# Rework of the tail: earlier adds of the half-tile sums, reordered final PSUM accumulation, and statistics of the last layer norm

A Trainium2 kernel in Tile, reviewed for correctness before it was run.

## The reference

~~~python
import math
import jax, jax.numpy as jnp
from jax import lax
import numpy as np
D_MODEL = 1024
BATCH = 1
SEQ = 512
DEPTH = 1
HEAD_DIM = 64
ROPE_DIM = HEAD_DIM // 4
ROPE_THETA = 500000.0
Q_BLOCK = 128
A_HEADS = 8
A_KV_RANK = 256
A_TOPK_MAX = 256
IDX_HEADS = 8
IDX_DIM = 32
IDX_ROPE = IDX_DIM // 4
B_PATTERNS = ((128, 1), (512, 4), (2048, 16))
B_HEADS_PER_GROUP = 4
B_HEADS = B_HEADS_PER_GROUP * len(B_PATTERNS)
N_EXPERTS = 64
TOP_K = 8
N_GROUPS = 8
TOPK_GROUPS = 4
D_EXPERT = 256
D_SHARED = 256
ROUTED_SCALE = 2.5
MOE_BLOCK = 128
ALPHA = (2.0 * DEPTH) ** 0.25
BETA = (8.0 * DEPTH) ** -0.25
LN_EPS = 1e-5
RMS_EPS = 1e-6
IN_SIZES = (A_HEADS * HEAD_DIM, A_KV_RANK, ROPE_DIM, IDX_HEADS * IDX_DIM, IDX_DIM, IDX_HEADS,
            B_HEADS * HEAD_DIM, B_HEADS * HEAD_DIM, B_HEADS * HEAD_DIM, D_MODEL, D_MODEL)
IN_TOTAL = sum(IN_SIZES)
V_COL_BLOCK = 8
kernel_name = 'hybrid_dsa_dilated_moe_deepnorm'
def layer_norm(x, g, b):
    xf = x.astype(jnp.float32)
    mu = jnp.mean(xf, -1, keepdims=True)
    var = jnp.mean(jnp.square(xf - mu), -1, keepdims=True)
    y = (xf - mu) * lax.rsqrt(var + LN_EPS) * g.astype(jnp.float32) + b.astype(jnp.float32)
    return y.astype(x.dtype)
def rms_norm(x, g):
    xf = x.astype(jnp.float32)
    y = xf * lax.rsqrt(jnp.mean(jnp.square(xf), -1, keepdims=True) + RMS_EPS) * g.astype(jnp.float32)
    return y.astype(x.dtype)
def rope(x, pos):
    dim = x.shape[-1]
    inv = ROPE_THETA ** (-jnp.arange(0, dim, 2, dtype=jnp.float32) / dim)
    ang = pos.astype(jnp.float32)[:, :, None] * inv
    cos = jnp.cos(ang)[:, :, None, :]
    sin = jnp.sin(ang)[:, :, None, :]
    xf = x.astype(jnp.float32)
    x1, x2 = xf[..., :dim // 2], xf[..., dim // 2:]
    return jnp.concatenate([x1 * cos - x2 * sin, x2 * cos + x1 * sin], -1).astype(x.dtype)
def partial_rope(x, pos, rot):
    return jnp.concatenate([rope(x[..., :rot], pos), x[..., rot:]], -1)
def to_blocks(x):
    b, s = x.shape[:2]
    return jnp.moveaxis(x.reshape(b, s // Q_BLOCK, Q_BLOCK, *x.shape[2:]), 1, 0)
def from_blocks(x):
    y = jnp.moveaxis(x, 0, 1)
    return y.reshape(y.shape[0], y.shape[1] * y.shape[2], *y.shape[3:])
def dsa_mixer(q_a, ckv, k_rope, iq, ik, iw, w_uk, w_uv):
    s_len = q_a.shape[1]
    n_sel = min(A_TOPK_MAX, s_len // 4)
    scale = HEAD_DIM ** -0.5
    key_pos = jnp.arange(s_len)
    def block(args):
        qb, iqb, iwb, start = args
        tq = start + jnp.arange(Q_BLOCK)
        causal = key_pos[None, :] <= tq[:, None]
        s = jnp.einsum('bthd,bsd->bths', iqb, ik)
        score = jnp.einsum('bths,bth->bts', jax.nn.relu(s), iwb).astype(jnp.float32)
        score = jnp.where(causal[None], score, -jnp.inf)
        _, idx = lax.top_k(score, n_sel)
        valid = idx <= tq[None, :, None]
        c_sel = jax.vmap(lambda c, i: c[i])(ckv, idx)
        r_sel = jax.vmap(lambda r, i: r[i])(k_rope, idx)
        q_lat = jnp.einsum('bthd,rhd->bthr', qb[..., ROPE_DIM:], w_uk)
        logits = (jnp.einsum('bthr,btkr->bthk', q_lat, c_sel)
                  + jnp.einsum('bthd,btkd->bthk', qb[..., :ROPE_DIM], r_sel)).astype(jnp.float32) * scale
        logits = jnp.where(valid[:, :, None, :], logits, -jnp.inf)
        p = jax.nn.softmax(logits, axis=-1).astype(c_sel.dtype)
        o_lat = jnp.einsum('bthk,btkr->bthr', p, c_sel)
        return jnp.einsum('bthr,rhd->bthd', o_lat, w_uv)
    starts = jnp.arange(s_len // Q_BLOCK, dtype=jnp.int32) * Q_BLOCK
    out = lax.map(block, (to_blocks(q_a), to_blocks(iq), to_blocks(iw), starts))
    return from_blocks(out)
def dilated_mixer(qb, kb, vb):
    s_len = qb.shape[1]
    scale = HEAD_DIM ** -0.5
    groups = []
    for g, (win, dil) in enumerate(B_PATTERNS):
        hs = slice(g * B_HEADS_PER_GROUP, (g + 1) * B_HEADS_PER_GROUP)
        groups.append((hs, win, dil, kb[:, :, hs], vb[:, :, hs]))
    def block(args):
        q, start = args
        tq = start + jnp.arange(Q_BLOCK)
        outs, lses = [], []
        for hs, win, dil, kg, vg in groups:
            n_keys = win // dil + 1
            kpos = tq[:, None] - dil * jnp.arange(n_keys)[None, :]
            valid = kpos >= 0
            kpos = jnp.maximum(kpos, 0)
            ksel = jnp.take(kg, kpos, axis=1)
            vsel = jnp.take(vg, kpos, axis=1)
            l = jnp.einsum('bthd,btjhd->bthj', q[:, :, hs], ksel).astype(jnp.float32) * scale
            l = jnp.where(valid[None, :, None, :], l, -jnp.inf)
            m = jnp.max(l, -1, keepdims=True)
            e = jnp.exp(l - m)
            den = jnp.sum(e, -1)
            o = jnp.einsum('bthj,btjhd->bthd', e, vsel.astype(jnp.float32)) / den[..., None]
            outs.append(o)
            lses.append(m[..., 0] + jnp.log(den))
        wts = jax.nn.softmax(jnp.stack(lses), axis=0)
        return jnp.sum(wts[..., None] * jnp.stack(outs), axis=0).astype(q.dtype)
    starts = jnp.arange(s_len // Q_BLOCK, dtype=jnp.int32) * Q_BLOCK
    return from_blocks(lax.map(block, (to_blocks(qb), starts)))
def routed_experts(hf, top_idx, top_w, w1_e, w3_e, w2_e):
    n_tok, d = hf.shape
    n_asg = n_tok * TOP_K
    flat_e = top_idx.reshape(-1).astype(jnp.int32)
    flat_t = jnp.repeat(jnp.arange(n_tok, dtype=jnp.int32), TOP_K)
    flat_w = top_w.reshape(-1)
    order = jnp.argsort(flat_e)
    se, st, sw = flat_e[order], flat_t[order], flat_w[order]
    counts = jnp.bincount(flat_e, length=N_EXPERTS)
    padded = (counts + MOE_BLOCK - 1) // MOE_BLOCK * MOE_BLOCK
    start = jnp.cumsum(counts) - counts
    pend = jnp.cumsum(padded)
    pstart = pend - padded
    dest = pstart[se] + (jnp.arange(n_asg) - start[se])
    n_rows = n_asg + N_EXPERTS * MOE_BLOCK
    n_blk = n_rows // MOE_BLOCK
    row_t = jnp.full((n_rows,), n_tok, jnp.int32).at[dest].set(st)
    row_w = jnp.zeros((n_rows,), hf.dtype).at[dest].set(sw.astype(hf.dtype))
    blk_e = jnp.minimum(jnp.searchsorted(pend, jnp.arange(n_blk) * MOE_BLOCK, side='right'), N_EXPERTS - 1)
    x_pad = jnp.concatenate([hf, jnp.zeros((1, d), hf.dtype)], 0)
    def step(acc, inp):
        t, w, e = inp
        xb = x_pad[t]
        hb = jax.nn.silu(xb @ w1_e[e]) * (xb @ w3_e[e])
        return acc.at[t].add((hb @ w2_e[e]) * w[:, None]), None
    acc, _ = lax.scan(step, jnp.zeros((n_tok + 1, d), hf.dtype),
                      (row_t.reshape(n_blk, MOE_BLOCK), row_w.reshape(n_blk, MOE_BLOCK), blk_e))
    return acc[:n_tok]
def moe(h, w_router, router_bias, w1_e, w3_e, w2_e, ws1, ws3, ws2):
    b, s, d = h.shape
    hf = h.reshape(-1, d)
    n_tok = hf.shape[0]
    scores = jax.nn.sigmoid((hf @ w_router).astype(jnp.float32))
    biased = scores + router_bias.astype(jnp.float32)
    grp = biased.reshape(n_tok, N_GROUPS, N_EXPERTS // N_GROUPS)
    grp_score = jnp.sum(lax.top_k(grp, 2)[0], -1)
    _, gidx = lax.top_k(grp_score, TOPK_GROUPS)
    gmask = jnp.any(gidx[..., None] == jnp.arange(N_GROUPS), axis=1)
    emask = jnp.repeat(gmask, N_EXPERTS // N_GROUPS, axis=1)
    _, top_idx = lax.top_k(jnp.where(emask, biased, -jnp.inf), TOP_K)
    top_s = jnp.take_along_axis(scores, top_idx, axis=1)
    top_w = top_s / jnp.sum(top_s, -1, keepdims=True) * ROUTED_SCALE
    routed = routed_experts(hf, top_idx, top_w, w1_e, w3_e, w2_e)
    shared = (jax.nn.silu(hf @ ws1) * (hf @ ws3)) @ ws2
    return (routed + shared).reshape(b, s, d)
def hybrid_layer(x, positions, w_in, b_gate, g_kv, w_uk, w_uv, w_branch_a, w_branch_b, w_o,
                 ln1_g, ln1_b, w_router, router_bias, w1_e, w3_e, w2_e, ws1, ws3, ws2, ln2_g, ln2_b):
    b, s, d = x.shape
    proj = x @ w_in
    splits = np.cumsum(IN_SIZES)[:-1].tolist()
    aq, ckv, akr, iq, ik, iw, bq, bk, bv, ga, gb = jnp.split(proj, splits, axis=-1)
    g_a = jax.nn.sigmoid(ga + b_gate[:d])
    g_b = jax.nn.sigmoid(gb + b_gate[d:])
    aq = partial_rope(aq.reshape(b, s, A_HEADS, HEAD_DIM), positions, ROPE_DIM)
    ckv = rms_norm(ckv, g_kv)
    akr = rope(akr[:, :, None, :], positions)[:, :, 0]
    iq = partial_rope(iq.reshape(b, s, IDX_HEADS, IDX_DIM), positions, IDX_ROPE)
    ik = partial_rope(ik[:, :, None, :], positions, IDX_ROPE)[:, :, 0]
    iw = iw * (IDX_HEADS * IDX_DIM) ** -0.5
    a_out = dsa_mixer(aq, ckv, akr, iq, ik, iw, w_uk, w_uv).reshape(b, s, A_HEADS * HEAD_DIM)
    bq = partial_rope(bq.reshape(b, s, B_HEADS, HEAD_DIM), positions, ROPE_DIM)
    bk = partial_rope(bk.reshape(b, s, B_HEADS, HEAD_DIM), positions, ROPE_DIM)
    bv = bv.reshape(b, s, B_HEADS, HEAD_DIM)
    b_out = dilated_mixer(bq, bk, bv).reshape(b, s, B_HEADS_PER_GROUP * HEAD_DIM)
    mix = (g_a * (a_out @ w_branch_a) + g_b * (b_out @ w_branch_b)) @ w_o
    h = layer_norm(ALPHA * x + mix, ln1_g, ln1_b)
    ffn = moe(h, w_router, router_bias, w1_e, w3_e, w2_e, ws1, ws3, ws2)
    return layer_norm(ALPHA * h + ffn, ln2_g, ln2_b)
def setup_inputs(seed: int = 0) -> dict:
    key = jax.random.key(seed)
    ks = jax.random.split(key, 24)
    f32 = jnp.float32
    L, D = DEPTH, D_MODEL
    def nrm(k, shape, scale):
        return jax.random.normal(k, shape, f32) * scale
    x = jax.random.normal(ks[0], (BATCH, SEQ, D), f32)
    offset = jax.random.randint(ks[1], (BATCH, 1), 0, 4096, dtype=jnp.int32)
    positions = offset + jnp.arange(SEQ, dtype=jnp.int32)[None, :]
    col_scale = jnp.concatenate([jnp.full((n,), BETA if i == V_COL_BLOCK else 1.0, f32)
                                 for i, n in enumerate(IN_SIZES)])
    w_in = nrm(ks[2], (L, D, IN_TOTAL), D ** -0.5) * col_scale
    b_gate = nrm(ks[3], (L, 2 * D), 0.02)
    g_kv = 1.0 + nrm(ks[4], (L, A_KV_RANK), 0.02)
    w_uk = nrm(ks[5], (L, A_KV_RANK, A_HEADS, HEAD_DIM - ROPE_DIM), A_KV_RANK ** -0.5)
    w_uv = nrm(ks[6], (L, A_KV_RANK, A_HEADS, HEAD_DIM), BETA * A_KV_RANK ** -0.5)
    w_branch_a = nrm(ks[7], (L, A_HEADS * HEAD_DIM, D), BETA * (A_HEADS * HEAD_DIM) ** -0.5)
    w_branch_b = nrm(ks[8], (L, B_HEADS_PER_GROUP * HEAD_DIM, D), BETA * (B_HEADS_PER_GROUP * HEAD_DIM) ** -0.5)
    w_o = nrm(ks[9], (L, D, D), BETA * D ** -0.5)
    ln1_g = 1.0 + nrm(ks[10], (L, D), 0.02)
    ln1_b = nrm(ks[11], (L, D), 0.02)
    w_router = nrm(ks[12], (L, D, N_EXPERTS), D ** -0.5)
    router_bias = nrm(ks[13], (L, N_EXPERTS), 0.01)
    w1_e = nrm(ks[14], (L, N_EXPERTS, D, D_EXPERT), BETA * D ** -0.5)
    w3_e = nrm(ks[15], (L, N_EXPERTS, D, D_EXPERT), BETA * D ** -0.5)
    w2_e = nrm(ks[16], (L, N_EXPERTS, D_EXPERT, D), BETA * D_EXPERT ** -0.5)
    ws1 = nrm(ks[17], (L, D, D_SHARED), BETA * D ** -0.5)
    ws3 = nrm(ks[18], (L, D, D_SHARED), BETA * D ** -0.5)
    ws2 = nrm(ks[19], (L, D_SHARED, D), BETA * D_SHARED ** -0.5)
    ln2_g = 1.0 + nrm(ks[20], (L, D), 0.02)
    ln2_b = nrm(ks[21], (L, D), 0.02)
    return {'x': x, 'positions': positions, 'w_in': w_in, 'b_gate': b_gate, 'g_kv': g_kv,
            'w_uk': w_uk, 'w_uv': w_uv, 'w_branch_a': w_branch_a, 'w_branch_b': w_branch_b,
            'w_o': w_o, 'ln1_g': ln1_g, 'ln1_b': ln1_b, 'w_router': w_router,
            'router_bias': router_bias, 'w1_e': w1_e, 'w3_e': w3_e, 'w2_e': w2_e,
            'ws1': ws1, 'ws3': ws3, 'ws2': ws2, 'ln2_g': ln2_g, 'ln2_b': ln2_b}
def reference(x, positions, w_in, b_gate, g_kv, w_uk, w_uv, w_branch_a, w_branch_b, w_o,
              ln1_g, ln1_b, w_router, router_bias, w1_e, w3_e, w2_e, ws1, ws3, ws2, ln2_g, ln2_b):
    h = x
    for l in range(DEPTH):
        h = hybrid_layer(h, positions, w_in[l], b_gate[l], g_kv[l], w_uk[l], w_uv[l],
                         w_branch_a[l], w_branch_b[l], w_o[l], ln1_g[l], ln1_b[l],
                         w_router[l], router_bias[l], w1_e[l], w3_e[l], w2_e[l],
                         ws1[l], ws3[l], ws2[l], ln2_g[l], ln2_b[l])
    return h
_drawn_inputs = setup_inputs
def setup_inputs(seed=0):
    import zlib
    import numpy as np
    out = dict(_drawn_inputs(seed))
    spreads = {}
    factors = {'b_gate': 8.0,
     'g_kv': 8.0,
     'w_uk': 3.266,
     'w_branch_b': 3.103,
     'ln2_g': 2.951,
     'ln2_b': 2.748}
    for name, (base, spread) in spreads.items():
        noise = np.random.default_rng([zlib.crc32(name.encode()), seed]).standard_normal(out[name].shape)
        drawn = base * np.exp(spread * noise) if base else spread * noise
        out[name] = __import__('jax').numpy.asarray(drawn.astype(out[name].dtype))
    for name, factor in factors.items():
        out[name] = (out[name] * factor).astype(out[name].dtype)
    return out
~~~

## The kernel before

This version passed the check below.

Parts that the change does not touch are left out, as marked.

~~~python
import math
from contextlib import ExitStack
import numpy as np
import concourse.bass as bass
import concourse.tile as tile
from concourse import mybir
F32 = mybir.dt.float32
F32R = mybir.dt.float32r
BF16 = mybir.dt.bfloat16
I32 = mybir.dt.int32
AF = mybir.ActivationFunctionType
OP = mybir.AluOpType
AX = mybir.AxisListType
PSUM = bass.MemoryType.PSUM
DRAM = bass.MemoryType.DRAM
S, D = 512, 1024
NE = 64
N_STAT = 4
N_HALF = 6
R_HALF = 36
N_SOLO = N_HALF
N_BOTH = (NE - N_STAT - N_SOLO - 2 * N_HALF) // 2
N_TURN = N_HALF
N_END = N_BOTH - 3 * N_TURN
Q_B, Q_S, Q_H, Q_W, Q_END = (0, 3, 7), 2, 5, 9, N_STAT + 9 * N_TURN
C_B, C_S, C_H, C_W, C_END = (0, 2, 5), 1, 3, 6, N_STAT + 6 * N_TURN
N_COL = C_END + N_END
EMPTY = 2048.0
ALPHA = 2.0 ** 0.25
NEG = -1.0e30
FILL = -3.0e38
REPL = -3.4e38
MAGIC = 12582912.0
TWO_PI = 6.283185307179586
# ... lines 35 to 37 left out
PI_LIM = 3.1415925
_C = {}
# ... lines 40 to 44 left out
NCST = _n
NCST1 = _C["ident"][0]
def const_pack():
# ... lines 48 to 77 left out
    put("rq", np.where((np.arange(128) // 64)[None, :] == (np.arange(128) // 64)[:, None], np.tile(rq, 2)[None], -7.0))
# ... lines 79 to 131 left out
def hybrid_layer_kernel(tc, xT, xn, pos, w_idx, w_blk, w_uk, w_uv, w_ab, w_o, w_r, w_s13, w_s2, w_e, ln, b_gate,
# ... lines 133 to 135 left out
    V, A, T, G = nc.vector, nc.scalar, nc.tensor, nc.gpsimd
    mm = T.matmul
    cpool = es.enter_context(tc.tile_pool(name="cpool", bufs=1))
    pages = es.enter_context(tc.tile_pool(name="pages", bufs=16))
    spp = es.enter_context(tc.tile_pool(name="spp", bufs=3))
    xtp = es.enter_context(tc.tile_pool(name="xtp", bufs=2))
    w4 = es.enter_context(tc.tile_pool(name="w4", bufs=2))
    w2 = es.enter_context(tc.tile_pool(name="w2", bufs=7))
    sm = es.enter_context(tc.tile_pool(name="sm", bufs=2))
    ppj = es.enter_context(tc.tile_pool(name="ppj", bufs=4, space=PSUM))
    pss = es.enter_context(tc.tile_pool(name="pss", bufs=2, space=PSUM))
    pst = es.enter_context(tc.tile_pool(name="pst", bufs=1, space=PSUM))
    pso = es.enter_context(tc.tile_pool(name="pso", bufs=1, space=PSUM))
    dpool = es.enter_context(tc.tile_pool(name="dpool", bufs=1, space=DRAM))
    def page(shape, dt=F32, name="pg"):
        return pages.tile([128] + shape, dt, name=name, tag="g")
    def page_x(shape, dt=F32, name="px"):
        return xtp.tile([128] + shape, dt, name=name, tag="x")
    def t4(shape, dt=F32, name="t4"):
        return w4.tile([128] + shape, dt, name=name, tag="a")
    def t2(shape, dt=F32, name="t2"):
        return w2.tile([128] + shape, dt, name=name, tag="a")
    def small(shape, name, dt=F32, bufs=2):
        return sm.tile([128] + shape, dt, name=name, tag=name, bufs=bufs)
    def pj(name="pj"):
        return ppj.tile([128, 512], F32, name=name, tag="pj")
    def ps_s(name="ps_s"):
        return pss.tile([128, 512], F32, name=name, tag="s")
    def ps_t(dt=F32, n=512, name="ps_t"):
        return pst.tile([128, n], dt, name=name, tag="t")
    def ps_o(name="ps_o"):
        return pso.tile([128, 512], F32, name=name, tag="o")
# ... lines 168 to 191 left out
    c_all = cpool.tile([128, NCST - NCST1], F32, name="c_all")
# ... lines 193 to 195 left out
    tok_b = cpool.tile([128, 4, 2], BF16, name="tok_b")
    pos_i = cpool.tile([128, 8], I32, name="pos_i")
    bgh = cpool.tile([128, 16], F32, name="bgh")
    gkv = cpool.tile([128, 2], F32, name="gkv")
    rb = cpool.tile([128, NE], F32, name="rb")
# ... lines 201 to 204 left out
    identr = cpool.tile([128, 128], F32R, name="identr")
    identb = cpool.tile([128, 128], BF16, name="identb")
    ut_b = cpool.tile([128, 128], BF16, name="ut_b")
    ones_b = cpool.tile([128, 128], BF16, name="ones_b")
# ... lines 209 to 222 left out
    def work_tile(shape, dt, name):
        tag, bufs = sp_tags[0]
        sp_tags.append(sp_tags.pop(0))
        return spp.tile([128] + shape, dt, name=name, tag=tag, bufs=bufs)
    def parts(sp, a):
        return [sp[:, i].rearrange("p (a b) -> p a b", a=a) for i in range(2)]
    def split(raw, n, name="sp", eng=None, own=False):
        sp = page([2, n], F32R, name=name) if own else work_tile([2, n], F32R, name)
        hi, lo = parts(sp, raw.shape[1])
# ... lines 232 to 234 left out
    SPLITS, LOADS = 2, 4
# ... lines 236 to 275 left out
    def mm3(o_, ah, al, bh, bl, start, stop):
        mm(o_, lhsT=ah, rhs=bh, start=start, stop=False)
        mm(o_, lhsT=ah, rhs=bl, start=False, stop=False)
        mm(o_, lhsT=al, rhs=bh, start=False, stop=stop)
    late = []
    def flush():
        if late:
            next(late.pop(0), None)
    def block(N, prod, done):
        ps = [pj() for _ in range(4)]
        new = []
        kt = 0
# ... lines 288 to 310 left out
    cs = cpool.tile([128, 2, 8, 8], F32, name="cs")
    csi = cpool.tile([128, 2, 4, 4], F32, name="csi")
# ... lines 313 to 341 left out
    def rsqrt(v, n, name):
# ... lines 343 to 347 left out
        for it in range(3):
            V.tensor_tensor(q_, r_, r_, op=OP.mult)
            V.tensor_tensor(q_, q_, v, op=OP.mult)
            V.tensor_scalar(q_, q_, -0.5, 1.5, op0=OP.mult, op1=OP.add)
            n_ = small([n], name + f"_n{it}")
            V.tensor_tensor(n_, r_, q_, op=OP.mult)
            r_ = n_
        return r_
    def rsqrt1(v, name):
# ... lines 357 to 362 left out
        for it in range(3):
            q_ = small([1], name + f"_q{it}")
            V.scalar_tensor_tensor(q_, r_, vh, r_, op0=OP.mult, op1=OP.mult)
            n_ = small([1], name + f"_n{it}")
            V.scalar_tensor_tensor(n_, q_, 1.5, r_, op0=OP.add, op1=OP.mult)
            r_ = n_
        return r_
    iqT = [page_x([4, 512], F32R, name=f"iqT{i}") for i in range(2)]
    iw_sb = cpool.tile([128, 4, 8], F32, name="iw_sb")
# ... lines 372 to 376 left out
    def idx_post():
        for c in range(4):
# ... lines 379 to 397 left out
            for h2 in range(2):
                pt = ps_t(F32R) if h2 else pso.tile([128, 512], F32R, name="ps_o", tag="o")
# ... lines 400 to 404 left out
            pt = pso.tile([128, 512], F32R, name="ps_o", tag="o")
            T.transpose(pt[:, :128], stk.rearrange("p a b d -> p (a b d)"), identr)
            A.copy(ikT[:, c * 128:(c + 1) * 128], pt[:, :128])
            pt = ps_t()
            T.transpose(pt[:, :128], ap_, ident)
            A.copy(akrT[:, c * 128:(c + 1) * 128], pt[:, :128])
            yield
    selb = {0: C("cb")}
    def scores():
        sc23 = t4([1024], name="score")
        for c in (1, 2, 3):
# ... lines 416 to 418 left out
            for h in range(8):
                p_ = ps_s()
                mm(p_[:, :n], lhsT=iqT[h // 4][:, h % 4, c * 128:(c + 1) * 128], rhs=ikT[:, :n], start=True,
                   stop=True)
                rl = t2([512], name="rl")
                A.activation(rl[:, :n], p_[:, :n], AF.Relu)
# ... lines 425 to 451 left out
    def ckv_norm():
# ... lines 453 to 459 left out
        for r in range(2):
            pt = ps_o() if r else ps_t()
            for c in range(4):
                T.transpose(pt[:, c * 128:(c + 1) * 128], ckr[:, c, r * 128:(r + 1) * 128], ident)
            A.activation(ckT[:, 0, r], pt, AF.Copy, scale=gkv[:, r:r + 1])
            V.scalar_tensor_tensor(ckT[:, 1, r], pt, gkv[:, r:r + 1], ckT[:, 0, r], op0=OP.mult, op1=OP.subtract)
            yield
    def qk_done(dst, off):
        def f(c, ps):
# ... lines 469 to 474 left out
            for j in range(4):
                T.transpose(pt[:, j * 128:(j + 1) * 128], qt[:, 2 * j:2 * j + 2].rearrange("p h d -> p (h d)"),
                            ident)
            A.copy(dst[:, :, c * 128:(c + 1) * 128], pt.rearrange("p (j q) -> p j q", j=4))
            yield
# ... lines 480 to 482 left out
    def uk_pieces():
        def load(uraw=[]):
            if not uraw:
                uraw.append(page([2, 2, 512], name="uraw"))
                nc.sync.dma_start(uraw[0][:, 0], w_uk)
# ... lines 488 to 490 left out
    def ukuv():
        _, uh, ul = take()
        for j in range(4):
            p_ = pj()
            js = slice(j * 128, (j + 1) * 128)
            for r in range(2):
# ... lines 497 to 501 left out
        for c in range(4):
            p_ = pj()
            cc = slice(c * 128, (c + 1) * 128)
            for r in range(2):
# ... lines 506 to 533 left out
    def transpose_pair(aw, n):
        if n <= 256:
            pt = ps_t()
            for hh in range(2):
                for k in range(n // 128):
                    o_ = hh * n + k * 128
                    T.transpose(pt[:, o_:o_ + 128], aw[:, hh, k * 128:(k + 1) * 128], ident)
            A.copy(aw[:, 2, :2 * n], pt[:, :2 * n])
            yield
            return
        for hh in range(2):
            pt = ps_t()
            for k in range(n // 128):
                T.transpose(pt[:, k * 128:(k + 1) * 128], aw[:, hh, k * 128:(k + 1) * 128], ident)
            (V.tensor_copy if hh else A.copy)(aw[:, 2 + hh, :n], pt[:, :n])
            if hh == 0:
# ... lines 550 to 552 left out
    def att_tile():
        return spp.tile([128, 4, 512], F32, name="aw", tag="aw", bufs=2)
    def bursts(jobs, fill, nf, beside=None):
        one = two = None
        for job in jobs + [None, None]:
            for g in (one, two):
                if g is not None:
                    next(g, None)
            if job is not None:
                next(job)
            if one is not None:
                next(one, None)
            one, two = job, one
            for _ in range(nf(job)):
                next(fill, None)
                if beside is not None:
                    next(beside, None)
    HALF = [slice(0, 64), slice(64, 128)]
    aoT = [None, None]
    def sparse_jobs():
        aoT[:] = [page([4, 512], F32R, name=f"aoT{i}") for i in range(2)]
        po = {}
        def job(c, j):
# ... lines 576 to 579 left out
            for a in range(0, n, 256):
                w_ = slice(a, min(a + 256, n))
                for hh, pr in enumerate(HALF):
                    mm(ps[hh][:, w_], lhsT=aqT[pr, j, c * 128:(c + 1) * 128], rhs=akT[pr, j, w_], start=True, stop=True)
            aw = att_tile()
            mx = [small([1], "mx", bufs=4) for _ in range(2)]
            den = [small([1], "den", bufs=4) for _ in range(2)]
            softmax_rows(ps, n, selb[c], mx, den, aw)
            for hh in range(2):
                L = aw[:, hh, :n]
# ... lines 590 to 597 left out
            for k in range(c + 1):
                for hh, pr in enumerate(HALF):
                    h = 2 * j + hh
                    mm(po[c][pr, j * 128:(j + 1) * 128], lhsT=av[:, k, h * 64:(h + 1) * 64],
                       rhs=rows_of(aw, hh, n)[:, k * 128:(k + 1) * 128], start=(k == 0), stop=(k == c))
            if j == 3:
# ... lines 604 to 606 left out
    st0 = cpool.tile([128, 4, 2, 4], F32, name="st0")
    st1 = cpool.tile([128, 4, 2, 4], F32, name="st1")
    stn = cpool.tile([128, 4, 2, 4], F32, name="stn")
    boT = [None]
    ods = []
    def dilated_jobs(grp):
        if not ods:
            ods.append(page_x([2, 2, 512], name="od"))
        od = ods[0]
        stt_ = (st0, st1)[grp]
        po = {}
        def job(c, j):
            cc = slice(c * 128, (c + 1) * 128)
            ps = [ps_s(), ps_s()]
            if grp == 0:
# ... lines 622 to 625 left out
                for hh, pr in enumerate(HALF):
                    mm(ps[hh][:, :n], lhsT=bqk0[pr, j, cc], rhs=bqk0[pr, 2 + j, k0:k0 + n], start=True, stop=True)
            else:
                bq12, bk12 = dst["bq12"], dst["bk12"]
                n, bias = 256, C("dp")
                for g in range(2):
                    for hh, pr in enumerate(HALF):
                        mm(ps[hh][:, g * 128:(g + 1) * 128], lhsT=bq12[pr, 2 * g + j, cc],
                           rhs=bk12[pr, 2 * g + j, cc], start=True, stop=True)
            aw = att_tile()
            hs = [slice(2 * j + hh, 2 * j + hh + 1) for hh in range(2)]
# ... lines 637 to 643 left out
            for k in range(nk):
                for hh, pr in enumerate(HALF):
# ... lines 646 to 648 left out
                    else:
                        v_ = dst["bv12"][:, c, (4 * k + h) * 64:(4 * k + h + 1) * 64]
                    mm(po[c][pr, j * 128:(j + 1) * 128], lhsT=v_, rhs=rows_of(aw, hh, n)[:, k * 128:(k + 1) * 128],
                       start=(k == 0), stop=(k == nk - 1))
            if j == 1:
                A.copy(od[:, grp, :, cc], po[c][:, :256].rearrange("p (j q) -> p j q", j=2))
        return [job(c, j) for c in range(4) for j in range(2)]
    def dilated_join():
        od = ods[0]
        std = dpool.tile([S, 8], F32, name="std")
# ... lines 659 to 674 left out
        for j in range(2):
            pw = []
            for g in range(2):
                p_ = ps_s()
                for c in range(4):
                    wx = t2([2, 64], name="wx")
                    V.tensor_copy(wx, wgt[:, g, c, 2 * j:2 * j + 2].unsqueeze(2).broadcast_to([128, 2, 64]))
                    T.transpose(p_[:, c * 128:(c + 1) * 128], wx.rearrange("p a b -> p (a b)"), ident)
                pw.append(p_)
            bo = t2([512], name="bo")
# ... lines 685 to 692 left out
    accD = dpool.tile([2 * S, D], F32, name="accD")
# ... lines 694 to 701 left out
    def branches(b, sab):
        g_ = gt[b]
        hl = sab[b]
        for d in range(2):
# ... lines 706 to 710 left out
            for k in range(2):
                mm3(pb, hl[1][0][:, k, ds_], hl[1][1][:, k, ds_], boT[0][:, 0, k], boT[0][:, 1, k], k == 0, k == 1)
            if d == 0 and b < 3:
                sab.append(ab_load(b + 1))
            ga, gb = g_[:, d], g_[:, 2 + d]
# ... lines 716 to 833 left out
    pos1 = cpool.tile([128, 4, N_COL], F32, name="pos1")
    pos0 = cpool.tile([128, 4, N_STAT], F32, name="pos0")
    hD = dpool.tile([S, D], F32, name="hD")
    HQ = 1
    HV = 1
    YG = 0
    hz = [h_sb[1 - c // 2][:, c % 2] for c in range(4)]
    OST = (1,2,5,8)
    GA = 2
    FL = (1,4,1,4,1)
# ... lines 844 to 851 left out
    def wo_tile(c):
        ct = slice(c % 2 * 128, c % 2 * 128 + 128)
        ps = [pj() for _ in range(2)]
        src = wo_pieces() if c == 0 else iter(wo_sp)
        for half, k, (hi, lo) in src:
# ... lines 857 to 869 left out
    xsel = cpool.tile([128, 4, 4, NE], BF16, name="xsel")
    def route(c):
        cc = slice(c * 128, (c + 1) * 128)
        pl = ps_s()
        for kt in range(8):
            mm(pl[:, :NE], lhsT=hT[c // 2][:, c % 2, kt], rhs=wr_sb[:, kt], start=(kt == 0), stop=(kt == 7))
        yield
        rt = t2([4, NE], name="rt")
# ... lines 878 to 909 left out
    def h_rows(c):
# ... lines 911 to 915 left out
        for q in range(2):
            pt = ps_t() if q == 0 else ps_o()
            for k in range(4):
                kk_ = 4 * q + k
                T.transpose(pt[:, k * 128:(k + 1) * 128], hz[c][:, kk_ * 128:(kk_ + 1) * 128], ident)
            dst_ = hT[c // 2][:, c % 2, 4 * q:4 * q + 4].rearrange("p k t -> p (k t)")
            if q and c == 3 and HV:
                V.tensor_copy(dst_, pt)
            else:
# ... lines 925 to 935 left out
    def places(dst_, selx, n):
        pp = ps_o()
        for c in range(4):
            for c2 in range(c + 1):
                mm(pp[:, c * n:(c + 1) * n], lhsT=(ut_b if c2 == c else ones_b), rhs=selx[:, c2], start=(c2 == 0),
                   stop=(c2 == c))
        V.tensor_tensor(dst_, pp[:, :4 * n].rearrange("p (c e) -> p c e", c=4), selx, op=OP.mult)
    tws = cpool.tile([128, 4, N_STAT, 3], BF16, name="tws")
# ... lines 944 to 950 left out
    def slot_mm(oh, qs, tw_):
        pl = ps_o()
        if qs is None or tw_ is not None:
            for c in range(4):
                mm(pl[:, 0:2], lhsT=oh[:, c], rhs=tok_b[:, c], start=(c == 0), stop=(c == 3))
        if tw_ is not None:
            for c in range(4):
                mm(pl[:, 2:2 + 3 * len(qs)], lhsT=oh[:, c],
                   rhs=tw_[:, c, qs[0]:qs[0] + len(qs)].rearrange("p q a -> p (q a)"), start=(c == 0), stop=(c == 3))
        return pl
    rowf, last_rows = [], []
    def slot_rows(pl, half=False):
        lo_ = small([1], "li", bufs=4)
        V.tensor_scalar(lo_, pl[:, 1:2], EMPTY, None, op0=OP.add)
        ii = small([1], "ii", I32, bufs=8)
        V.tensor_tensor(ii, pl[:, 0:1], lo_, op=OP.add)
        rowf[:] = [(pl, lo_)]
        if not half:
            return [ii]
        jj = small([1], "jj", I32, bufs=6)
# ... lines 971 to 976 left out
    def half_weights(pl):
# ... lines 978 to 980 left out
        return wv
    def tile_list(oh, qs, tw_, half=False):
        pl = slot_mm(oh, qs, tw_)
        return [slot_rows(pl, half), half_weights(pl) if half else slot_weights(pl, len(qs))]
    plan = [([q], q, False) for q in range(N_STAT)]
    for m in range(N_TURN):
        q, c = N_STAT + Q_W * m, N_STAT + C_W * m
        b0, b1, b2 = [([q + a, q + a + 1], c + b, False) for a, b in zip(Q_B, C_B)]
        plan += [b0, ([q + Q_S], c + C_S, False), b1, ([q + Q_H, q + Q_H + 1], c + C_H, True), b2]
    plan += [([Q_END + 2 * m, Q_END + 2 * m + 1], C_END + m, False) for m in range(N_END)]
    def qv(t_, a):
        return t_[..., N_STAT + a:Q_END:Q_W]
# ... lines 993 to 1005 left out
    Pm = cpool.tile([128, 128], BF16, name="Pm")
    eid = cpool.tile([1, NE], I32, name="eid")
    tw = cpool.tile([128, 4, NE, 3], BF16, name="tw")
    selq = cpool.tile([128, 4, NE], BF16, name="selq")
    selt = cpool.tile([128, 4, N_COL], BF16, name="selt")
    def order():
# ... lines 1012 to 1014 left out
        for c in range(4):
            mm(pc[:, 0:NE], lhsT=ones_b, rhs=xsel[:, c, 0], start=(c == 0), stop=(c == 3))
        for c in range(4):
            mm(pc[:, NE:NE + 2], lhsT=seld[:, c].rearrange("p a e -> p (a e)"), rhs=ones_b[:, 0:2], start=(c == 0),
               stop=(c == 3))
        cn = small([NE + 2], "cn", bufs=1)
# ... lines 1021 to 1034 left out
        pe = ps_o()
        mm(pe[0:1, 0:NE], lhsT=ecol[0:NE], rhs=Pm[0:NE, 0:NE], start=True, stop=True)
        V.tensor_copy(eid, pe[0:1, 0:NE])
        pt = ps_t(BF16, 1024)
# ... lines 1039 to 1045 left out
        for a in range(2):
            pq = pj()
            for c in range(4):
                mm(pq[:, c * 128:(c + 1) * 128], lhsT=xT_[:, (2 * c + a) * 128:(2 * c + a + 1) * 128], rhs=Pm,
                   start=True, stop=True)
            pv = pq.rearrange("p (c b e) -> p c b e", c=4, b=2)
            if a == 0:
# ... lines 1053 to 1067 left out
    nbi = cpool.tile([1, NE + 1], I32, name="nbi")
    def spill():
        pc = ps_o()
        for c in range(4):
            mm(pc[0:1, 0:N_COL], lhsT=ones_b[:, 0:1], rhs=selt[:, c], start=(c == 0), stop=(c == 3))
        nt = t2([N_COL], name="nt")[0:1]
        V.tensor_scalar(nt, pc[0:1, 0:N_COL], 128.5, None, op0=OP.is_gt)
# ... lines 1075 to 1081 left out
    def gather_rows(ii, xg):
        G.indirect_dma_start(out=xg, out_offset=None, in_=hD[:, :],
                             in_offset=bass.IndirectOffsetOnAxis(ap=ii[:, 0:1], axis=0),
                             bounds_check=S - 1, oob_is_err=False)
        return xg
    def gather(i):
        xgs[i] = gather_rows(lists[i][0][0], xg2[i // 2 % (GA - 1)][:, i % 2])
    def xpose_to(xt, xg, q, parts=True):
        pt = ps_t()
        for k in range(4):
            kk_ = 4 * q + k
            T.transpose(pt[:, k * 128:(k + 1) * 128], xg[:, kk_ * 128:(kk_ + 1) * 128], ident)
        pv = pt.rearrange("p (k t) -> p k t", k=4)
        if parts:
# ... lines 1096 to 1098 left out
    def xpose(i, q):
        parts = not plan[i][2]
        if q == 0:
            xts[i] = page_x([2, 8, 128], F32R, name="xt") if parts else page_x([8, 128], name="xtn")
        xpose_to(xts[i], xgs[i], q, parts)
    def act_si(ph, w_):
# ... lines 1105 to 1107 left out
        return si
    def act_t(si, parts=True):
        pt = ps_o()
        for f in range(2):
            T.transpose(pt[:, f * 128:(f + 1) * 128], si[:, f * 128:(f + 1) * 128], ident)
        pv = pt[:, :256].rearrange("p (f t) -> p f t", f=2)
        if not parts:
            at = t2([2, 128], name="atn")
            A.copy(at, pv)
# ... lines 1117 to 1119 left out
        return at
    def finish(ii, py, half=False):
        y = t4([D], name="y")
        for n in range(2):
            A.copy(y[:, n * 512:(n + 1) * 512], py[n])
        n = 2 * S if half else S
        G.indirect_dma_start(out=accD[0:n, :], out_offset=bass.IndirectOffsetOnAxis(ap=ii[-1][:, 0:1], axis=0),
                             in_=y, in_offset=None, compute_op=OP.add, bounds_check=n - 1, oob_is_err=False)
    sh_si, ysh = {}, {}
    def shared(c):
        cc = slice(c * 128, (c + 1) * 128)
        p_ = pj()
        for kt in range(8):
            mm(p_, lhsT=hT[c // 2][:, c % 2, kt], rhs=s13[kt // 4][:, kt % 4], start=(kt == 0), stop=(kt == 7))
            yield
        si = t2([256], name="si")
# ... lines 1136 to 1138 left out
    def shared_out(c):
        pt = ps_o()
        for f in range(2):
            T.transpose(pt[:, f * 128:(f + 1) * 128], sh_si[c][:, f * 128:(f + 1) * 128], ident)
        at = t2([2, 128], name="ats")
        A.copy(at, pt[:, :256].rearrange("p (f t) -> p f t", f=2))
        yield
        y = ysh[c] = hT[c // 2][:, c % 2].rearrange("p k t -> p (k t)")
        for n in range(2):
            py = pj()
            for f in range(2):
                mm(py, lhsT=at[:, f], rhs=s2[0][:, f, n * 512:(n + 1) * 512], start=(f == 0), stop=(f == 1))
                yield
            A.copy(y[:, n * 512:(n + 1) * 512], py)
# ... lines 1153 to 1166 left out
    LOOK = 2
    SH0, SHE = 30, 3
    OHP = 1
    AHEAD = 4
    units = []
    for i, (qs, _, half) in enumerate(plan):
        units += [(qs, i, True)] if half else [([q], i, False) for q in qs]
    NU = len(units)
    first_of = [u == 0 or units[u - 1][1] != units[u][1] for u in range(NU)]
    last_of = [u == NU - 1 or units[u + 1][1] != units[u][1] for u in range(NU)]
    def prefetch(q_end):
        for qs, _, _ in units:
            if qs[0] not in wts and qs[0] <= q_end:
                if len(qs) == 1:
                    wts[qs[0]] = expert_load(qs[0], None if qs[0] < N_STAT else eid)
# ... lines 1182 to 1188 left out
    WL = ((),(0,),(),(1,),(2,))
    steps = []
    for u in range(NU + 1):
        for p_ in range(4):
            if u < NU:
                steps.append((u, p_))
            if u > 0 and p_ in (2, 3):
                steps.append((u - 1, 2 + p_))
    pieces, lpend = {}, []
    todo = [st_ for st_ in steps if not units[st_[0]][2]]
    todo.reverse()
    def split_next(eng=None):
        u, p_ = st_ = todo.pop()
        q = units[u][0][0]
        if p_ == 0 and eng is None:
            prefetch(q + AHEAD)
        wp = wts[q][p_ // 2].rearrange("p (k n) -> p k n", k=4)
        pieces[st_] = split(wp[:, 2 * (p_ % 2):2 * (p_ % 2) + 2], 1024, eng=eng)
    A.activation(small([1], "warm", bufs=1), ident[:, 0:1], AF.Silu)
    with tc.manual_schedule(engines={mybir.EngineType.PE, mybir.EngineType.SP, mybir.EngineType.Pool}):
        ch = [h_rows(c) for c in range(4)]
        for c in range(4):
            for n, _ in enumerate(wo_tile(c)):
                if c and n in ((0, 5) if c == 3 else (0, 7)):
                    next(ch[c - 1], None)
                elif c > 1 and n in (1, 2, 3):
                    next(ch[c - 2], None)
            for j in WL[c]:
# ... lines 1217 to 1267 left out
    LG = (1,)
    ln2, zs = [], []
    phs, sis, ats, pys = {}, {}, {}, {}
    with tc.manual_schedule():
# ... lines 1272 to 1275 left out
        for n, (u, p_) in enumerate(steps):
# ... lines 1277 to 1280 left out
            if n in (2, 3):
                lists[n - 2] += tile_list(ohs[n - 2], tiles[n - 2], tws)[1:]
            if lpend and p_ == 3:
                j, oh = lpend.pop()
                lists[j] = tile_list(oh, tiles[j], tw, plan[j][2])
                if j == len(tiles) - 1:
                    rf = small([1], "rowf", bufs=1)
                    V.tensor_tensor(rf, rowf[0][0][:, 0:1], rowf[0][1], op=OP.add)
                    last_rows.append(rf)
            if p_ == 0 and first and n and i + GA < len(tiles):
                gather(i + GA)
            j = i + GA + 1
            if first and p_ == 1 + OHP and N_STAT <= j < len(tiles):
                lpend.append((j, one_hot(pos1, plan[j][1], 2 if plan[j][2] else 1)))
            if n == max(OST) + 1:
                spill()
            if n >= SH0 and n % SHE == 0:
                fill_sh(1)
            if n == len(steps) - 8:
                ln2.append(ln_bcast(1, "ln2", nc.sync))
                for c in range(4):
                    zs.append(page([2, D], name="z"))
                    nc.sync.dma_start(zs[c][:, 1], accD[S + c * 128:S + (c + 1) * 128])
            if half and p_ == 0:
                prefetch(qs[1] + AHEAD)
            if p_ == 0 and u - 1 in phs:
                sis[u - 1] = act_si(phs.pop(u - 1), weights_of(u - 1))
            while len(pieces) <= LOOK and todo:
                split_next()
            if not half:
                hi, lo = pieces.pop((u, p_))
            if p_ < 4:
                if p_ == 0:
                    phs[u] = ps_s()
                for r in range(2):
                    k = 2 * p_ + r
                    if half:
                        for q, hs in zip(qs, HALF):
                            w13 = wts[q][k // 4].rearrange("p (k n) -> p k n", k=4)
                            mm(phs[u][hs], lhsT=xts[i][:, k, hs], rhs=w13[:, k % 4], start=(k == 0), stop=(k == 7))
                    else:
                        mm3(phs[u], xts[i][:, 0, k], xts[i][:, 1, k], hi[:, r], lo[:, r], k == 0, k == 7)
            else:
                f = p_ - 4
                if first and f == 0:
                    pys[i] = [pj(), pj()]
                for n_ in range(2):
                    if half:
                        for q, hs in zip(qs, HALF):
                            mm(pys[i][n_][hs], lhsT=ats[u][:, f, hs],
                               rhs=wts[q][2][:, f * D + n_ * 512:f * D + (n_ + 1) * 512], start=(f == 0), stop=(f == 1))
                    else:
                        mm3(pys[i][n_], ats[u][:, 0, f], ats[u][:, 1, f], hi[:, n_], lo[:, n_], first and f == 0,
                            last and f == 1)
                if last and f == 1 and i < len(tiles) - 1:
                    finish(lists[i][0], pys.pop(i), half)
            if p_ == 1 and u - 1 in sis:
                ats[u - 1] = act_t(sis.pop(u - 1), not units[u - 1][2])
            if p_ == 1 and last and i + 1 < len(tiles):
                xpose(i + 1, 0)
            if p_ == 4 and u + 2 < NU and last_of[u + 1]:
                xpose(units[u + 1][1] + 1, 1)
            if n == 2:
                xpose(1, 1)
            if u == NU - 1 and p_ == 3:
                sis[u] = act_si(phs.pop(u), weights_of(u))
                ats[u] = act_t(sis.pop(u), not half)
        for c in range(4):
            V.tensor_tensor(ysh[c], ysh[c], zs[c][:, 1], op=OP.add)
            zs[c] = zs[c][:, 0]
        yb = page([D + 512], name="yb")
        y, back = yb[:, :D], yb[:, D:].rearrange("p (c t) -> p c t", c=4)
        for c in range(4):
            V.tensor_scalar(back[:, c], C("iota1"), last_rows[0], 1.0 - 128.0 * c, op0=OP.subtract, op1=OP.is_equal)
        py = pys.pop(len(tiles) - 1)
        A.copy(y[:, :512], py[0])
        V.tensor_copy(y[:, 512:], py[1])
    def overflow():
        with tc.If(nc.values_load(nbi[0:1, NE:NE + 1], min_val=0, max_val=1) > 0):
            posq = t2([4, NE], name="posq")
            to_positions(posq, pos1)
            for d in range(2):
                V.tensor_scalar(qv(posq, Q_H + d), qv(posq, Q_H + d), 64.0, None, op0=OP.add)
            with tc.For_i(0, NE, 1) as q:
                with tc.If(nc.values_load(nbi[0:1, bass.ds(q, 1)], min_val=0, max_val=1) > 0):
                    w_ = expert_load(q, eid)
                    pc, wc = t2([4, 1], name="pc"), t2([4, 1, 3], BF16, name="wc")
                    V.tensor_copy(pc, posq[:, :, bass.ds(q, 1)])
                    V.tensor_copy(wc, tw[:, :, bass.ds(q, 1)])
                    for b in range(1, 5):
                        pb = t2([4, 1], name="pb")
                        V.tensor_scalar(pb, pc, -128.0 * b, None, op0=OP.add)
                        ii, wv = tile_list(one_hot(pb, 0), [0], wc)
                        xg = page([D], name="xgo")
                        G.memset(xg, 0.0)
                        gather_rows(ii[0], xg)
                        xt = page_x([2, 8, 128], F32R, name="xt")
                        xpose_to(xt, xg, 0)
                        xpose_to(xt, xg, 1)
                        ph = ps_s()
                        for p_ in range(4):
                            hi, lo = split(w_[p_ // 2].rearrange("p (k n) -> p k n", k=4)[:, 2 * (p_ % 2):][:, :2], 1024)
                            for r in range(2):
                                k = 2 * p_ + r
                                mm3(ph, xt[:, 0, k], xt[:, 1, k], hi[:, r], lo[:, r], k == 0, k == 7)
                        at = act_t(act_si(ph, wv[:, 0:1]))
                        py = [pj(), pj()]
                        for f in range(2):
                            hi, lo = split(w_[2].rearrange("p (k n) -> p k n", k=4)[:, 2 * f:2 * f + 2], 1024)
                            for n_ in range(2):
                                mm3(py[n_], at[:, 0, f], at[:, 1, f], hi[:, n_], lo[:, n_], f == 0, f == 1)
                        finish(ii, py)
    overflow()
    with tc.manual_schedule():
        for c in range(4):
            nc.sync.dma_start(zs[c], accD[c * 128:(c + 1) * 128])
            V.tensor_tensor(zs[c], zs[c], ysh[c], op=OP.add)
        zp = {}
        def sums(c):
            zp[c] = [(ps_s if c == 1 else pj)() for _ in range(2)]
            for n_ in range(2):
                mm(zp[c][n_], lhsT=ident, rhs=zs[c][:, n_ * 512:(n_ + 1) * 512], start=True, stop=False)
            for n_ in range(2):
                mm(zp[c][n_], lhsT=back[:, c], rhs=y[:, n_ * 512:(n_ + 1) * 512], start=False, stop=True)
        junk = page([2, 512], name="junk")
        eps = small([1], "eps", bufs=1)
        V.memset(eps, 1e-5)
        A.activation(small([1], "warm2", bufs=1), eps, AF.Sqrt)
        nm, var = {}, {}
        def stats(c):
            nm[c], var[c] = small([1], "nm2", bufs=4), small([1], "var2", bufs=4)
            if c in (1, 2):
                s_ = small([2, 2], "s2")
                for i in range(2):
                    A.activation(junk[:, i], zp[c][i], AF.Copy, accum_out=s_[:, 0, i:i + 1])
                V.tensor_scalar(nm[c], s_[:, 0, 0:1], s_[:, 0, 1:2], -1.0 / D, op0=OP.add, op1=OP.mult)
                for i in range(2):
                    A.activation(junk[:, i], zp[c][i], AF.Square, bias=nm[c], accum_out=s_[:, 1, i:i + 1])
                yield
                V.tensor_scalar(var[c], s_[:, 1, 0:1], s_[:, 1, 1:2], 1.0 / D, op0=OP.add, op1=OP.mult)
                return
            bs, mv = small([2, 6], "bs2"), small([2], "mv2")
            for i in range(2):
                V.bn_stats(bs[:, i], zp[c][i])
            V.bn_aggr(mv, bs)
            yield
            V.tensor_scalar(nm[c], mv[:, 0:1], -1.0, None, op0=OP.mult)
            V.tensor_copy(var[c], mv[:, 1:2])
        for c in range(3):
            sums(c)
        st = stats(0)
        next(st)
        for c in range(4):
            drain(st)
            h_ = [slice(i * 512, (i + 1) * 512) for i in range(2)]
            p_, vh = small([1], "rs_p"), small([1], "rs_v")
            A.activation(p_, var[c], AF.Sqrt, bias=eps)
            V.tensor_scalar(vh, var[c], 1e-5, -0.5, op0=OP.add, op1=OP.mult)
            for i in range(2):
                V.scalar_tensor_tensor(zs[c][:, h_[i]], zp[c][i], nm[c], ln2[0][:, 0, h_[i]], op0=OP.add, op1=OP.mult)
                if i == 0:
                    V.reciprocal(p_, p_)
                    V.scalar_tensor_tensor(vh, p_, vh, p_, op0=OP.mult, op1=OP.mult)
            V.scalar_tensor_tensor(p_, vh, 1.5, p_, op0=OP.add, op1=OP.mult)
            if c == 0:
                sums(3)
            if c < 3:
                st = stats(c + 1)
                next(st)
            V.scalar_tensor_tensor(zs[c], zs[c], p_, ln2[0][:, 1], op0=OP.mult, op1=OP.add)
            nc.sync.dma_start(out[c * 128:(c + 1) * 128], zs[c])
    es.close()
_ORDER = ["xT", "xn", "pos", "w_idx", "w_blk", "w_uk", "w_uv", "w_ab", "w_o", "w_r", "w_s13", "w_s2", "w_e", "ln",
          "b_gate", "g_kv", "rbias", "cst"]
def kernel(**inputs):
    import concourse.bacc as _bacc
    from concourse.bass_utils import run_bass_kernel_spmd as _run
    nc = _bacc.Bacc("TRN2", target_bir_lowering=False, num_devices=1, dynamic_dma_scratch_size=2048)
    packed = pack_inputs(inputs)
    arrays, args = {}, []
    for name in _ORDER:
        a = np.ascontiguousarray(packed[name])
        arrays[f"in_{name}_dram"] = a
        args.append(nc.dram_tensor(f"in_{name}_dram", a.shape, mybir.dt.from_np(a.dtype), kind="ExternalInput").ap())
    args.append(nc.dram_tensor("out_0_dram", (S, D), F32, kind="ExternalOutput").ap())
    with tile.TileContext(nc) as tc:
        hybrid_layer_kernel(tc, *args)
    r = _run(nc, [arrays], core_ids=[0])
    return r.results[0]["out_0_dram"].reshape(1, S, D)
~~~

## The change

The change shortens the critical path after the last expert. The adds of the second half of `accD` into the shared-expert rows move into the last unit's steps. For the first two row blocks the shared rows are accumulated on the tensor engine before the routed rows arrive, instead of being added on the vector engine first. Row blocks 2 and 3 keep the vector add, issued later, and the statistics of block 3 move to the scalar engine to balance the two engines.

~~~diff
--- before.py
+++ after.py
@@ -1333,8 +1333,10 @@
                         mm3(pys[i][n_], ats[u][:, 0, f], ats[u][:, 1, f], hi[:, n_], lo[:, n_], first and f == 0,
                             last and f == 1)
                 if last and f == 1 and i < len(tiles) - 1:
                     finish(lists[i][0], pys.pop(i), half)
+            if u == NU - 1 and p_ < 4:
+                V.tensor_tensor(ysh[p_], ysh[p_], zs[p_][:, 1], op=OP.add)
             if p_ == 1 and u - 1 in sis:
                 ats[u - 1] = act_t(sis.pop(u - 1), not units[u - 1][2])
             if p_ == 1 and last and i + 1 < len(tiles):
                 xpose(i + 1, 0)
@@ -1344,11 +1346,9 @@
                 xpose(1, 1)
             if u == NU - 1 and p_ == 3:
                 sis[u] = act_si(phs.pop(u), weights_of(u))
                 ats[u] = act_t(sis.pop(u), not half)
-        for c in range(4):
-            V.tensor_tensor(ysh[c], ysh[c], zs[c][:, 1], op=OP.add)
-            zs[c] = zs[c][:, 0]
+        zs = [z_[:, 0] for z_ in zs]
         yb = page([D + 512], name="yb")
         y, back = yb[:, :D], yb[:, D:].rearrange("p (c t) -> p c t", c=4)
         for c in range(4):
             V.tensor_scalar(back[:, c], C("iota1"), last_rows[0], 1.0 - 128.0 * c, op0=OP.subtract, op1=OP.is_equal)
@@ -1393,24 +1393,32 @@
     overflow()
     with tc.manual_schedule():
         for c in range(4):
             nc.sync.dma_start(zs[c], accD[c * 128:(c + 1) * 128])
-            V.tensor_tensor(zs[c], zs[c], ysh[c], op=OP.add)
         zp = {}
-        def sums(c):
+        def ahead(c):
             zp[c] = [(ps_s if c == 1 else pj)() for _ in range(2)]
             for n_ in range(2):
-                mm(zp[c][n_], lhsT=ident, rhs=zs[c][:, n_ * 512:(n_ + 1) * 512], start=True, stop=False)
+                mm(zp[c][n_], lhsT=ident, rhs=ysh[c][:, n_ * 512:(n_ + 1) * 512], start=True, stop=False)
+        def sums(c):
+            early = c in zp
+            if not early:
+                zp[c] = [pj() for _ in range(2)]
             for n_ in range(2):
-                mm(zp[c][n_], lhsT=back[:, c], rhs=y[:, n_ * 512:(n_ + 1) * 512], start=False, stop=True)
+                mm(zp[c][n_], lhsT=back[:, c], rhs=y[:, n_ * 512:(n_ + 1) * 512], start=not early, stop=False)
+            for n_ in range(2):
+                mm(zp[c][n_], lhsT=ident, rhs=zs[c][:, n_ * 512:(n_ + 1) * 512], start=False, stop=True)
+        ahead(0)
+        ahead(1)
+        V.tensor_tensor(zs[2], zs[2], ysh[2], op=OP.add)
         junk = page([2, 512], name="junk")
         eps = small([1], "eps", bufs=1)
         V.memset(eps, 1e-5)
         A.activation(small([1], "warm2", bufs=1), eps, AF.Sqrt)
         nm, var = {}, {}
         def stats(c):
             nm[c], var[c] = small([1], "nm2", bufs=4), small([1], "var2", bufs=4)
-            if c in (1, 2):
+            if c:
                 s_ = small([2, 2], "s2")
                 for i in range(2):
                     A.activation(junk[:, i], zp[c][i], AF.Copy, accum_out=s_[:, 0, i:i + 1])
                 V.tensor_scalar(nm[c], s_[:, 0, 0:1], s_[:, 0, 1:2], -1.0 / D, op0=OP.add, op1=OP.mult)
@@ -1442,8 +1450,9 @@
                     V.reciprocal(p_, p_)
                     V.scalar_tensor_tensor(vh, p_, vh, p_, op0=OP.mult, op1=OP.mult)
             V.scalar_tensor_tensor(p_, vh, 1.5, p_, op0=OP.add, op1=OP.mult)
             if c == 0:
+                V.tensor_tensor(zs[3], zs[3], ysh[3], op=OP.add)
                 sums(3)
             if c < 3:
                 st = stats(c + 1)
                 next(st)
~~~

## The check

The check is the build for the chip, then a run in the instruction-level simulator with its race detector on. The run must end, and the outputs must be finite and agree with the reference within bounds. The ways it can end:

A. it passes
B. a data race: two accesses to the same memory (SBUF, PSUM or DRAM) that nothing orders, a PSUM bank conflict among them
C. a semaphore race: a wait that different increments can meet, or an increment or clear that is not ordered with a wait and can change what the wait sees
D. deadlock or hang: instructions wait on each other for ever, whether the build finds the cycle, the simulator stops, or the run times out
E. NaN or inf turns up in an output or on the way
F. wrong values: finite, but they differ from the reference by more than the check allows
G. a read of memory that was never written or still holds another tile's data, or an access out of bounds
H. the build refuses the kernel: no space, an operand or instruction that the hardware rules do not allow, or a check of the builder such as low-precision accumulation
I. the chip stops the program with an error

## The review, before the run

**Do the moved adds find their operands?**
- `zs` is filled when `n == len(steps) - 8`. The plan gives NU = 4 + 6·8 + 6 = 58 units and 348 steps. The last eight are (57,0), (57,1), (57,2), (56,4), (57,3), (56,5), (57,4), (57,5).
- Index 340 is therefore (57,0). The four pages and their DMAs are issued at the top of that same step, before the new add.
- The guard `u == NU - 1 and p_ < 4` fires exactly once for each of 0 to 3. Nothing in the loop body rebinds `p_` or `u`.
- `ysh[c]` comes from `shared_out`, driven by `fill_sh(1)` every third step from 30, about 104 calls before step 340. The visible generators need about 13 advances per block, or 52 in all. All four rows are complete long before.

**Deadlock over pages.** This deserves the least trust: V now waits in program order for the `zs` DMAs while later splits still have to release weight pages.
- With `LOOK = 2`, the splits through (57,2) precede the first add, (56,4) precedes the second, (57,3) the third, and (56,5) and (57,4) the fourth.
- At the first add, the unreleased weight pages are `wts[62][2]`, `wts[63][1]` and `wts[63][2]`.
- Adding `ln2` and four `zs` gives 8. `hT` (two, presumably pages) and `xg2` (one) give 11 of 16.
- Expert 63 was requested when expert 59 was split, so no weight load stands behind `zs` on SP.
- The `zs` DMAs read `accD[S:]`. Only half tiles scatter there, and the last of those finished many steps earlier. No cycle appears.

**Rebinding.** `zs = [z_[:, 0] for z_ in zs]` is in the enclosing function's scope, so `sums` sees the new list. The later DMA writes half 0 of each page, while the moved adds read half 1.

**The sum itself.**
- Blocks 0 and 1: `ahead` opens each bank with `start=True` on `ysh`. `sums` then adds `back`·`y` with `start=not early`, that is False, and closes with `zs`. V does not add `ysh` for these blocks, so nothing is counted twice.
- Blocks 2 and 3: V adds `ysh` into `zs`. `back`·`y` starts the bank and `zs` closes it.
- Each accumulator fills a bank of its own. By the Trainium skill's PSUM page, a first matmul clears the written-bits only of its own bank and quadrants. The groups opened for blocks 0 and 1 are therefore not disturbed by each other or by block 2.

**PSUM slots.** Block 0 takes two `pj`, block 1 both `ps_s`, and block 2 the other two `pj`, after the last `py` has been copied out. `sums(3)` reuses block 0's banks. It is issued after both `scalar_tensor_tensor` reads of `zp[0]`, and PE waits for that release.

**Orders between engines.** The add into `zs[3]` precedes `sums(3)`, and the add into `zs[2]` precedes `sums(2)`. V overwrites `zs[0]` only after reading `zp[0]`, which already depends on PE having read `zs[0]`. Tile tracks all these edges.

**Dtypes.** `ysh` is a view of `hT` and is now a matmul operand against F32 `ident`. `hT` already feeds plain `mm` for the router and the shared expert, whose second product is visibly F32. F32 is the consistent reading, though its declaration is left out. An F32R tile here would risk a refused operand pair.

**Statistics for c = 3.** `if c:` sends it down the path already used for blocks 1 and 2. `s2` has two slots and its third use follows the last read of the first. `var2` and `nm2` have four. `sums(3)` is issued at c = 0, well before `stats(3)` starts at c = 2. `Copy` and `Square` with fp32 sums over 1024 elements are accurate enough for a layer norm.

**Overflow path.** It scatters only to `accD[0:S]`, so reading the second half early loses nothing. The first half is still read after it.

**Numerics.** In the sum itself, only the order of fp32 additions changes.

Chances: A 91%, B 1%, C 1%, D 2%, E 0.5%, F 2%, G 1%, H 1%, I 0.5%.

Forecast: A.

## The result

The version passed the check. It also gave the right result on a Trainium2 chip.

## Which parts matter

Each of these was run through the same check:

- the change without its part at lines 1337 to 1337 (from `if p_ == 1 and u - 1 in sis:`) of the kernel before: gave wrong values ("output 0 (1, 512, 1024): relative error 2.413e-02 (under 2e-2 is asked for); farthest at (0, 404, 606): -1.3119454383850098 for -1.9316860437393188")
- the change without its part at lines 1348 to 1350 (from `for c in range(4):`) of the kernel before: gave wrong values ("output 0 (1, 512, 1024): relative error 2.406e-02 (under 2e-2 is asked for); farthest at (0, 404, 606): -2.5403146743774414 for -1.9316860437393188")
- the change without its part at lines 1397 to 1404 (from `V.tensor_tensor(zs[c], zs[c], ysh[c], op=OP.add)`) of the kernel before: gave wrong values ("output 0 (1, 512, 1024): relative error 4.858e-02 (under 2e-2 is asked for); farthest at (0, 436, 428): -1.0801823139190674 for -2.6243135929107666")

## Why

The change moves one contribution and splits another. What matters is that every output row receives the shared row, the second half of `accD` and the first half of `accD` once each; the last tile's rows come through `back`, as before.

**The half-tile sums.** `V.tensor_tensor(ysh[p_], ysh[p_], zs[p_][:, 1], op=OP.add)` runs under `if u == NU - 1 and p_ < 4:`. With NU = 58, `steps` has 348 entries, and the last eight hold (57,0), (57,1), (57,2) and (57,3) once each. So each of the four row blocks is added once.

The `zs` pages are made and loaded when `n == len(steps) - 8`, which is step 340, (57,0). That block stands earlier in the body than the first add.

Two runs bound this from both sides. Without the added lines the check gave 2.413e-02 against the 2e-2 bound. With the old loop kept as well, it gave 2.406e-02. Both are farthest at (0, 404, 606), where the reference is -1.9317. The first gives -1.3119, about 0.62 above it, and the second -2.5403, about 0.61 below it. That is the mark of one quantity left out once and counted twice.

The second run also kept the old rebinding `zs[c] = zs[c][:, 0]`, which the comprehension replaces with the same effect.

**The shared rows.** Blocks 0 and 1 receive `ysh` through `ahead`, and blocks 2 and 3 through a vector add into `zs`. The third run put back the old add for all four blocks and the old `sums`. The new `V.tensor_tensor(zs[3], zs[3], ysh[3], op=OP.add)` at `c == 0` stayed, so block 3 received `ysh` twice. The error was 4.858e-02, farthest at row 436, which lies in block 3 (rows 384 to 511).

**The accumulation flags.** `ahead` opens the banks with `start=True`. `sums` then uses `start=not early`, which is False for blocks 0 and 1 and True for 2 and 3, and the `zs` product closes each group. A constant True would overwrite `ysh` in blocks 0 and 1. A constant False would leave blocks 2 and 3 without an opening matmul. Neither was run.

**Slots.** Block 0 holds two `pj`, block 1 both `ps_s`, and block 2 the other two `pj`. Block 3 needs block 0's pair. `sums(3)` stands in code after both `scalar_tensor_tensor` reads of `zp[0]`, so the holder's last reads come before the waiter. Placing it before those reads would make PE wait for a release that stands later in V's order. This order was not run.

**Vector adds against matmuls.** The add into `zs[2]` stands before `sums(2)`, and the add into `zs[3]` directly before `sums(3)`. V first overwrites `zs[0]` after `bn_stats` has read both halves of `zp[0]`, and those reads depend on PE having read `zs[0]`. The race detector was on and reported nothing.

**What stays open.** The `if c:` branch for the statistics of block 3 was not run on its own, and neither was the change without the add into `zs[3]`. The runs show no times. One passing run also does not show how much the overflow branch was exercised.

## On a chip

The version gave the right result on a Trainium2 chip, so the simulator pass is confirmed for that run. On the PSUM accumulation, the Trainium skill's PSUM page says that the chip does not guard the rules of the written-bits and that a mistake there shows only as wrong numbers, which the chip result speaks against.

## The review in hindsight

The forecast of a pass was right, and two steps decided it. The first was counting 348 steps and listing the last eight: this showed that the `zs` loads precede the first moved add and that the guard fires once per row block. The first two part runs bear out the need for exactly one add.

The second was the account of the sum per block, "V does not add `ysh` for these blocks, so nothing is counted twice". The run with the old adds restored shows what a double count of `ysh` does, but in block 3, where its farthest error lies; no run tests a double count in blocks 0 and 1.

The dtype of `ysh` as a matmul operand was rightly marked as resting on a declaration that is left out. The build accepted it.

The review put its least trust in the account of the pages. Its count of 11 of 16 was consistent with the pass, but no run tests that margin.

## What to carry to other kernels

When a contribution moves to another place or another engine, list for every row block each place that adds it, and check that the count is one. The two runs on the half-tile sums went wrong with zero adds and with two, by nearly equal amounts in opposite directions at the farthest element. When a term is moved into a PSUM accumulation, follow the start flag per block, because on trn2 a later matmul that repeats the start clears the written-bits of its bank in the quadrants it writes and overwrites what was already summed in the elements it writes, without any error.
